# Adaptive-norm hybrid mixer block with LRU, convolution and top-4 mixture of experts

A Trainium2 kernel in Tile, and a series of changes to it. Each change is traced through the code, then its result is given.

`mixer` builds the LRU and convolution branches from weights split into high and low float32r halves, and `router` picks four experts per token and packs the 2,048 assignments into ranked units of at most 256 tokens. `experts` runs `NU` = 39 units in the order of `ORDER`, each in 12 weight pieces: `load` brings a piece into one of five `raw` buffers, `split` divides it over four `wh` and `wl` slots, and `products` multiplies it into the `mmb` banks. During a unit the rows of the next one are located (`mark`, `find`), gathered (`fetch`) and transposed through the `trb` banks (`turn`, `turned`), while `gate` and `gate_turn` carry the activations into `hs`. Registers counted on the chip choose blocks of 128 and 128, 128, or 64 rows, and `finish` scatters the results to `y_d`, which `final` adds up. `experts` follows the written order, and the framework adds waits for each read after write, write after read and write after write on a tile, except between two matmuls or PE transposes, which get queue order only.

## The inputs

The reference program's inputs, by name, type and shape:

~~~text
x: float32 [1, 512, 1024]
c: float32 [1, 1024]
w_ada: float32 [1, 1024, 6144]
b_ada: float32 [1, 6144]
w_in: float32 [1, 1024, 6144]
b_in: float32 [1, 6144]
w_cv_dw: float32 [1, 31, 1024]
b_cv_dw: float32 [1, 1024]
ln_cv_g: float32 [1, 1024]
ln_cv_b: float32 [1, 1024]
w_cv_out: float32 [1, 1024, 1024]
w_lru_conv: float32 [1, 4, 1024]
b_lru_conv: float32 [1, 1024]
w_lru_a: float32 [1, 8, 128, 128]
b_lru_a: float32 [1, 1024]
w_lru_x: float32 [1, 8, 128, 128]
b_lru_x: float32 [1, 1024]
lru_lambda: float32 [1, 1024]
w_lru_out: float32 [1, 1024, 1024]
w_o: float32 [1, 1024, 1024]
b_o: float32 [1, 1024]
ln1_g: float32 [1, 1024]
ln1_b: float32 [1, 1024]
w_router: float32 [1, 1024, 32]
b_router: float32 [1, 32]
w_up: float32 [1, 32, 1024, 2048]
b_up: float32 [1, 32, 2048]
w_down: float32 [1, 32, 1024, 1024]
b_down: float32 [1, 32, 1024]
ln2_g: float32 [1, 1024]
ln2_b: float32 [1, 1024]
~~~

## The kernel

This version passes the check below. Parts that the changes do not touch are left out, as marked.

~~~python
from contextlib import ExitStack
import concourse.bass as bass
import concourse.tile as tile
from concourse import mybir
from concourse._compat import with_exitstack
FT = mybir.dt.float32
FR = mybir.dt.float32r
BF = mybir.dt.bfloat16
I32 = mybir.dt.int32
U32 = mybir.dt.uint32
AF = mybir.ActivationFunctionType
OP = mybir.AluOpType
ET = mybir.EngineType
D = 1024
S = 512
P = 128
NT = S // P
KD = D // P
E = 32
TOPK = 4
CK = 31
LK = 4
EPS = 1e-5
ALPHA = 2.0 ** 0.25
UNIT = 256
NU = 39
NC40 = 40
R_RAW = 5
POOL_AT = 1536
PC = {}
# ... lines 31 to 35 left out
NPC = _n
ROWS = {"c": 0, "b_o": 1, "ln1_g": 2, "ln1_b": 3, "ln2_g": 4, "ln2_b": 5}
def bcast(ap, off, n, parts=P):
    return bass.AP(tensor=ap.tensor, offset=ap.offset + off, ap=[[0, parts], [1, n]])
@with_exitstack
def tile_hybrid_block(ctx, tc, A, out, dbg=None):
    nc = tc.nc
    V, SC, G, PE, SP = nc.vector, nc.scalar, nc.gpsimd, nc.tensor, nc.sync
    dbg = dbg or {}
    const = ctx.enter_context(tc.tile_pool(name="const", bufs=1))
    dram = ctx.enter_context(tc.tile_pool(name="dram", bufs=1, space=bass.MemoryType.DRAM))
    u2_d = dram.tile([S, D], FT, name="u2_d")
    h_d = dram.tile([S, D], FT, name="h_d")
    y_d = dram.tile([TOPK * S, D], FT, name="y_d")
    pc = const.tile([P, NPC], FT, name="pc")
    SP.dma_start(pc, A["pcols"])
    ident = const.tile([P, P], FT, name="ident")
    ones = const.tile([P, P], FT, name="ones")
    V.memset(ones, 1.0)
    jp = const.tile([P, P], I32, name="jp")
    G.iota(jp, pattern=[[1, P]], base=0, channel_multiplier=-1)
    V.tensor_scalar(ident, jp, 0.0, None, op0=OP.is_equal)
    eps = const.tile([P, 1], FT, name="eps")
    V.memset(eps, EPS)
    mod = const.tile([P, 48], FT, name="mod")
    def pcol(name, i, n=1):
        return pc[:, PC[name] + i:PC[name] + i + n]
    R = {}
# ... lines 64 to 66 left out
def mixer(ctx, tc, A, const, dram, pc, pcol, ident, ones, eps, mod, u2_d, h_d, jp, R, dbg):
    nc = tc.nc
    V, SC, G, PE, SP = nc.vector, nc.scalar, nc.gpsimd, nc.tensor, nc.sync
    st = ExitStack()
    main = st.enter_context(tc.tile_pool(name="main", bufs=1))
    mmp = st.enter_context(tc.tile_pool(name="mmp", bufs=5, space=bass.MemoryType.PSUM))
    trp = st.enter_context(tc.tile_pool(name="trp", bufs=2, space=bass.MemoryType.PSUM))
    cst = ExitStack()
    cvp = cst.enter_context(tc.tile_pool(name="cvp", bufs=1))
    def h8(name, dt=FT):
        return main.tile([P, 2048], dt, name=name, tag="h8", bufs=10)
    def t2(name, dt=FT):
        tag, n = {"pr": ("pr", 2), "sg": ("sg", 3), "gb": ("sg", 3), "m": ("sg", 3), "yh": ("yo", 3), "yo": ("yo", 3),
                  "gx": ("yo", 3)}.get(name, ("t2", 2))
        return cvp.tile([P, 512], dt, name=name, tag=tag, bufs=n)
    def cvslot(name):
        return cvp.tile([P, CK - 1 + S], FT, name=name, tag="cv", bufs=10)
    def psum():
        return mmp.tile([P, 512], FT, name="mm")
    late = iter([("ada", i) for i in range(8, 24)])
    def lates(n):
        return [x for _, x in zip(range(n), late)]
    seq = [("ada", 0), ("ada", 4), ("in", 8), ("ada", 1), ("ada", 5), ("in", 9), ("ada", 2), ("ada", 6), ("ada", 3),
           ("ada", 7), ("in", 12), ("in", 13)]
# ... lines 91 to 98 left out
    seq += [("o", i) for i in range(4)]
    at = {x: i for i, x in enumerate(seq)}
    src = {"ada": lambda i: A["w_ada"][256 * i:256 * i + 256, :].rearrange("(a p) k -> p a k", p=P),
           "in": lambda i: A["w_in"][i], "lru": lambda i: A["w_lru"], "lo": lambda i: A["w_lru_out"][i],
           "co": lambda i: A["w_cv_out"][i], "o": lambda i: A["w_o"][i]}
    raws, splits = {}, {}
    lwh = main.tile([P, 2048], FR, name="lwh", tag="lw", bufs=2)
    lwl = main.tile([P, 2048], FR, name="lwl", tag="lw", bufs=2)
    loaded = [0]
    def load_to(n):
        while loaded[0] < min(n, len(seq)):
            kind, i = seq[loaded[0]]
            t = main.tile([P, 2048], FT, name="raw", tag="raw", bufs=3)
            d = t if kind != "ada" else t.rearrange("p (a k) -> p a k", a=2)
            SP.dma_start(d, src[kind](i))
            raws[kind, i] = t
            loaded[0] += 1
    def split(kind, i, hi=None, lo=None):
        if (kind, i) in splits:
            return
        n = at[kind, i]
        load_to(n + 1)
        raw = raws.pop((kind, i))
        if kind == "lru":
            hi, lo = lwh, lwl
        hi = hi if hi is not None else main.tile([P, 2048], FR, name="whi", tag="whi", bufs=2)
        lo = lo if lo is not None else main.tile([P, 2048], FR, name="wlo", tag="wlo", bufs=2)
        SC.copy(hi, raw)
        c = 2048 if kind == "lo" or kind == "in" and (i < 8 or i >= 20) else POOL_AT
        V.tensor_sub(lo[:, :c], raw[:, :c], hi[:, :c])
        if c < 2048:
            G.tensor_sub(lo[:, c:], raw[:, c:], hi[:, c:])
        splits[kind, i] = (hi, lo)
        follow(n)
    def follow(n):
        load_to(n + 4)
        while n + 1 < len(seq) and seq[n + 1][0] == "ada" and seq[n + 1][1] >= 8:
            n += 1
            ada_late(seq[n][1])
            load_to(n + 4)
    def ada(i):
        n = at["ada", i]
        load_to(n + 1)
        w = raws.pop(("ada", i))
        for a in range(2):
            j = 2 * i + a
            wj = w[:, a * D:(a + 1) * D]
            V.scalar_tensor_tensor(wj, wj, 1.0, cs, op0=OP.mult, op1=OP.mult, accum_out=mod[:, j:j + 1])
        load_to(n + 4)
    def ada_late(i):
        w = raws.pop(("ada", i))
        v = w.rearrange("p (a k) -> p a k", a=2)
        G.tensor_mul(v, v, cs[:, None, :].to_broadcast([P, 2, D]))
        for a in range(2):
            wj = w[:, a * D:(a + 1) * D]
            SC.activation(wj, wj, AF.Identity, accum_out=mod[:, 2 * i + a:2 * i + a + 1])
    def mm3(ps, w, x, start, stop):
        (wh, wl), (xh, xl) = w, x
        PE.matmul(ps, wh, xh, start=start, stop=False)
        PE.matmul(ps, wh, xl, start=False, stop=False)
        PE.matmul(ps, wl, xh, start=False, stop=stop)
    def cols(kind, i, j, mv):
        hi, lo = splits[kind, i]
        hi, lo = hi.rearrange("p (k n) -> p k n", k=KD), lo.rearrange("p (k n) -> p k n", k=KD)
        ps = psum()
        c = slice(j * P, (j + 1) * P)
        for k in range(KD):
            (mh, ml) = mv[k // 4]
            mh, ml = mh.rearrange("p (k n) -> p k n", k=4), ml.rearrange("p (k n) -> p k n", k=4)
            mm3(ps, (hi[:, k, c], lo[:, k, c]), (mh[:, k % 4], ml[:, k % 4]), k == 0, k == KD - 1)
        return ps
    cs = cvp.tile([P, D], FT, name="cs")
    cb = h8("cb")
# ... lines 172 to 178 left out
    def norm_stats(x, name):
        bn = const.tile([P, 2, 6], FT, name="bn" + name)
        for a in range(2):
            V.bn_stats(bn[:, a, :], x[:, a * 512:(a + 1) * 512])
        mv = const.tile([P, 4], FT, name="mv" + name)
        V.bn_aggr(mv[:, 0:2], bn.rearrange("p a b -> p (a b)"))
        SC.activation(mv[:, 2:3], mv[:, 1:2], AF.Sqrt, bias=eps)
        V.reciprocal(mv[:, 2:3], mv[:, 2:3])
        V.scalar_tensor_tensor(mv[:, 3:4], mv[:, 0:1], -1.0, mv[:, 2:3], op0=OP.mult, op1=OP.mult)
        return mv[:, 2:3], mv[:, 3:4]
    for T in range(NT):
        x = xs[T // 2][:, (T % 2) * D:(T % 2 + 1) * D]
        r, nb = norm_stats(x, f"x{T}")
        SC.activation(x, x, AF.Identity, bias=nb, scale=r)
    uT = [(h8(f"uh{i}", FR), h8(f"ul{i}", FR)) for i in range(2)]
    def uturn(k):
        V.tensor_add(mod[:, k:k + 1], mod[:, k:k + 1], pcol("b_ada", k))
        V.tensor_scalar(mod[:, 8 + k:9 + k], mod[:, 8 + k:9 + k], pcol("b_ada", 8 + k), 1.0, op0=OP.add, op1=OP.add)
        pt = trp.tile([P, 512], FT, name="tr")
        for T in range(NT):
            PE.transpose(pt[:, T * P:(T + 1) * P], xs[T // 2][:, (T % 2) * D + k * P:(T % 2) * D + (k + 1) * P], ident)
        u = t2("u")
        SC.activation(u, pt, AF.Identity, bias=mod[:, k:k + 1], scale=mod[:, 8 + k:9 + k])
        c = slice((k % 4) * 512, (k % 4 + 1) * 512)
        V.tensor_copy(uT[k // 4][0][:, c], u)
# ... lines 204 to 206 left out
    for i in range(4):
# ... lines 208 to 211 left out
        if i < 2:
            split("in", 8 + i)
    s8 = const.tile([P, 8], FT, name="s8")
    softplus_neg8(nc, const, s8, pcol("lam", 0, 8))
    ns8 = const.tile([P, 8], FT, name="ns8")
# ... lines 217 to 219 left out
    def ahead(kind, i):
        split(kind, i)
        if (kind, i) in nxt and nxt[kind, i][0] not in ("o",):
            split(*nxt[kind, i])
    qd, qp = [], []
    def run(q, n):
        while n and q:
            f = next(q[0], None)
            if f is None:
                q.pop(0)
                continue
            f()
            n -= 1
    yl = {}
    lrug = {}
    def lru_in(g, q=()):
        yb = h8(f"yb{g}")
        for c in (2 * g, 2 * g + 1):
            run(q, 4)
            ahead("in", 8 + c)
            for j in range(2):
# ... lines 241 to 246 left out
                SC.activation(y, zp[:, LK - 1:LK - 1 + S], AF.Identity, bias=pcol("b_lc", t),
                              scale=pcol("w_lc", t * LK + LK - 1))
                for k in range(LK - 1):
                    V.scalar_tensor_tensor(y, zp[:, k:k + S], pcol("w_lc", t * LK + k), y, op0=OP.mult, op1=OP.add)
        lrug[g] = [yb]
    def lru_gate(g, q=()):
        lg = h8(f"lg{g}")
        for c in (2 * g, 2 * g + 1):
            run(q, 4)
            ahead("in", 12 + c)
            for j in range(2):
                t = 2 * c + j
                ps = cols("in", 12 + c, j, uT)
                SC.activation(lg[:, (t % 4) * 512:(t % 4 + 1) * 512], ps, AF.Identity, bias=pcol("b_in", 24 + t))
        lrug[g].append(lg)
# ... lines 262 to 279 left out
    def lru_act(g):
        yb, lg, ga, a = lrug[g]
        for i in range(4):
            t, c = 4 * g + i, slice(i * 512, (i + 1) * 512)
            SC.activation(a[:, c], ga[:, c], AF.Exp, scale=s8[:, t:t + 1])
        for i in range(4):
            t, c = 4 * g + i, slice(i * 512, (i + 1) * 512)
            SC.activation(ga[:, c], ga[:, c], AF.Tanh, scale=ns8[:, t:t + 1])
            q = t2("a2")
            SC.activation(q, a[:, c], AF.Square)
# ... lines 290 to 295 left out
        def head(i):
            t, c = 4 * g + i, slice(i * 512, (i + 1) * 512)
            V.tensor_mul(yb[:, c], yb[:, c], ga[:, c])
            V.tensor_tensor_scan(ga[:, c], a[:, c], yb[:, c], 0.0, op0=OP.mult, op1=OP.add)
            if "lru" in dbg:
                SP.dma_start(dbg["lru"][t * P:(t + 1) * P, :], ga[:, c])
            V.tensor_mul(lg[:, c], ga[:, c], lg[:, c])
        def cut(i):
            if i == 0:
                yl[g] = (h8(f"ylh{g}", FR), h8(f"yll{g}", FR))
            c = slice(i * 512, (i + 1) * 512)
            SC.copy(yl[g][0][:, c], lg[:, c])
            V.tensor_sub(yl[g][1][:, c], lg[:, c], yl[g][0][:, c])
# ... lines 309 to 314 left out
    def conv_ops_dve(t):
        def first():
            acc[t] = cvslot(f"acc{t}")
            SC.activation(acc[t][:, :S], ya[t][:, CK - 1:], AF.Identity, bias=pcol("b_dw", t),
                          scale=pcol("w_dw", t * CK + CK - 1))
        yield first
        for k in range(CK - 1):
            yield lambda k=k: V.scalar_tensor_tensor(acc[t][:, :S], ya[t][:, k:k + S], pcol("w_dw", t * CK + k),
                                                     acc[t][:, :S], op0=OP.mult, op1=OP.add)
    def conv_ops_pool(t):
        def first():
            acc[t] = cvslot(f"acc{t}")
            SC.activation(acc[t][:, :S], ya[t][:, CK - 1:], AF.Identity, bias=pcol("b_dw", t),
                          scale=pcol("w_dw", t * CK + CK - 1))
        yield first
        def tap(k):
            pr = t2("pr")
            SC.activation(pr, ya[t][:, k:k + S], AF.Copy, scale=pcol("w_dw", t * CK + k))
            G.tensor_add(acc[t][:, :S], acc[t][:, :S], pr)
        for k in range(CK - 1):
            yield lambda k=k: tap(k)
    sg = {}
    def cv_gate(c):
        ahead("in", 4 + c)
        for j in range(2):
            ps = cols("in", 4 + c, j, uT)
            sg[2 * c + j] = t2("sg")
            SC.activation(sg[2 * c + j], ps, AF.Sigmoid, bias=pcol("b_in", 8 + 2 * c + j))
    def cv_val(c):
        ahead("in", c)
        for j in range(2):
            t = 2 * c + j
            ps = cols("in", c, j, uT)
            ya[t] = cvslot(f"ya{t}")
            V.memset(ya[t][:, :CK - 1], 0.0)
            V.scalar_tensor_tensor(ya[t][:, CK - 1:], ps, pcol("b_in", t), sg[t], op0=OP.add, op1=OP.mult)
            if t in dve_t:
                qd.append(conv_ops_dve(t))
            else:
                qp.append(conv_ops_pool(t))
# ... lines 355 to 372 left out
    def merge_a(c):
        ahead("in", 16 + c)
        for j in range(2):
            t = 2 * c + j
            if t % 4 == 0:
                gam[t // 4] = h8(f"ga_{t // 4}")
            ps = cols("in", 16 + c, j, uT)
            SC.activation(gam[t // 4][:, (t % 4) * 512:(t % 4 + 1) * 512], ps, AF.Sigmoid, bias=pcol("b_in", 32 + t))
# ... lines 381 to 418 left out
    rs = t2("rs")
    SC.activation(rs, ps, AF.Sqrt, bias=eps, scale=1.0 / D)
    V.reciprocal(rs, rs)
    merge_a(3)
    cvx = [(h8(f"cvh{i}", FR), h8(f"cvl{i}", FR)) for i in range(2)]
    for t in range(8):
        V.tensor_mul(acc[t][:, :S], acc[t][:, :S], rs)
        SC.activation(acc[t][:, :S], acc[t][:, :S], AF.Silu, bias=pcol("lncv_b", t), scale=pcol("lncv_g", t))
        c = slice((t % 4) * 512, (t % 4 + 1) * 512)
        SC.copy(cvx[t // 4][0][:, c], acc[t][:, :S])
# ... lines 429 to 448 left out
    for i in range(4):
        if i < 2:
            split("o", i)
        else:
            split("o", i, h8("woh", FR), h8("wol", FR))
        wo.append(splits["o", i])
    V.tensor_add(mod[:, 16:48], mod[:, 16:48], pcol("b_ada", 16, 32))
# ... lines 456 to 458 left out
    hp = hst.enter_context(tc.tile_pool(name="hp", bufs=1))
    R.update(router(tc, A, const, hp, ident, jp, dbg))
    rA, rB = h8("rA"), h8("rB")
    rC = main.tile([P, 2048], FT, name="rC", tag="raw", bufs=3)
    g1, gb, l1g, l1b = rA[:, :D], rA[:, D:], rB[:, :D], rB[:, D:]
    sc2, sh2 = rC[:, :D], rC[:, D:]
    def row_of(dst, j0):
        for a in range(2):
            pt = trp.tile([P, 512], FT, name="tr")
            for j in range(4):
                PE.transpose(pt[:, j * P:(j + 1) * P], mod[:, j0 + 4 * a + j:j0 + 4 * a + j + 1].to_broadcast([P, P]),
                             ident)
            SC.copy(dst[:, a * 512:(a + 1) * 512], pt)
    SP.dma_start(l1g, bcast(A["rows"], ROWS["ln1_g"] * D, D))
# ... lines 473 to 475 left out
    for T in range(NT):
        if T % 2 == 0:
            x2 = main.tile([P, 2048], FT, name="x2", tag="lw", bufs=2)
# ... lines 479 to 485 left out
    def hproj(T):
        x = xt[T]
        SC.activation(x, x, AF.Copy, scale=ALPHA)
        G.tensor_add(x, x, gb)
        t = hp.tile([P, D], FT, name="t", tag="t", bufs=2)
        for n in range(2):
# ... lines 492 to 499 left out
            V.tensor_mul(t[:, c], ps, g1[:, c])
        return t
    def hnorm(T, t):
        V.tensor_add(t, t, xt[T])
        r, nb = norm_stats(t, f"h{T}")
        SC.activation(t, t, AF.Identity, bias=nb, scale=r)
        V.tensor_mul(t, t, l1g)
        h = hp.tile([P, D], FT, name="h", tag="h", bufs=2)
# ... lines 508 to 511 left out
        r, nb = norm_stats(h, f"u{T}")
        SC.activation(t, h, AF.Identity, bias=nb, scale=r)
        V.tensor_mul(t, t, sc2)
        (V if T > 1 else G).tensor_add(t, t, sh2)
# ... lines 516 to 518 left out
        uu = hp.tile([P, D], FT, name="uu")
        for a in range(2):
            pt = trp.tile([P, 512], FT, name="tr")
            for j in range(4):
                k = 4 * a + j
                PE.transpose(pt[:, j * P:(j + 1) * P], t[:, k * P:(k + 1) * P], ident)
            SC.copy(uu[:, a * 512:(a + 1) * 512], pt)
        ps = trp.tile([P, E], FT, name="lg", tag="lg", bufs=1)
# ... lines 527 to 537 left out
def router(tc, A, keep, const, ident, jp, dbg):
    nc = tc.nc
    V, SC, G, PE, SP = nc.vector, nc.scalar, nc.gpsimd, nc.tensor, nc.sync
    R = {}
    wr = const.tile([P, KD * E], FT, name="wr")
    SP.dma_start(wr, A["w_router"].rearrange("p k e -> p (k e)"))
    br = const.tile([P, E], FT, name="br")
    SP.dma_start(br, bcast(A["b_router"], 0, E))
    ones_b = const.tile([P, P], BF, name="ones_b")
    V.memset(ones_b, 1.0)
    tri_b = const.tile([P, P], BF, name="tri_b")
    V.tensor_scalar(tri_b, jp, 0.0, None, op0=OP.is_gt)
    it = const.tile([P, UNIT], I32, name="it")
    G.iota(it, pattern=[[1, UNIT]], base=1, channel_multiplier=0)
    slot1 = keep.tile([P, UNIT], FT, name="slot1")
    V.tensor_copy(slot1, it)
    num = const.tile([P, NC40], FT, name="num")
    V.tensor_scalar(num, slot1[:, :NC40], -1.0, None, op0=OP.add)
    pi = const.tile([P, 1], I32, name="pi")
    G.iota(pi, pattern=[[1, 1]], base=0, channel_multiplier=1)
    pf = const.tile([P, 1], FT, name="pf")
    V.tensor_copy(pf, pi)
    vid = const.tile([P, 1], FT, name="vid")
    V.tensor_scalar(vid, pf, 32.0, -32.0, op0=OP.is_ge, op1=OP.mult)
    V.tensor_add(vid, vid, pf)
    tok = const.tile([P, NT], FT, name="tok")
    for T in range(NT):
        V.tensor_scalar(tok[:, T:T + 1], pf, float(P * T - TOPK * S), None, op0=OP.add)
    aux = keep.tile([P, NT, NC40, 3], FT, name="aux")
    V.tensor_scalar(aux[:, :, :, 0], tok[:, :, None].to_broadcast([P, NT, NC40]), float(TOPK * S - S), None, op0=OP.add)
    off = keep.tile([P, 2], FT, name="off")
    V.memset(off[:, 0:1], float(S))
    V.memset(off[:, 1:2], float(TOPK * S))
    kp = const.tile([P, TOPK, E], FT, name="kp")
    for k in range(TOPK):
        V.memset(kp[:, k, :], float(k))
    selA = const.tile([P, 64], FT, name="selA")
    selB = const.tile([P, 64], FT, name="selB")
    for sel, a, b, v in ((selA, 0, 64, 0), (selA, 64, 96, -64), (selA, 96, 128, -96),
                         (selB, 64, 96, -32), (selB, 96, 128, -64)):
        V.tensor_scalar(sel[a:b], jp[a:b, :64], float(v), None, op0=OP.is_equal)
    C = const.tile([P, 4 * NC40], FT, name="C")
    V.memset(C, -1.0)
    for a, b, c in ((0, 64, 0), (64, 96, 1), (64, 96, 3), (96, 128, 2), (96, 128, 3)):
        V.tensor_copy(C[a:b, c * NC40:(c + 1) * NC40], num[a:b])
    w64 = const.tile([P, 64], FT, name="w64")
    V.tensor_scalar(w64, slot1[:, :64], -1.0, 64.0, op0=OP.mult, op1=OP.add)
    X = const.tile([P, NT, P], FT, name="X")
    M = const.tile([P, NT, E], BF, name="M")
    m8 = const.tile([P, NT, 8], FT, name="m8")
    oh = const.tile([P, NT, TOPK, E], FT, name="oh")
    ow = const.tile([P, NT, TOPK, E], FT, name="ow")
    def topk(T, ps):
        lg = const.tile([P, E], FT, name=f"lg{T}")
        ix = const.tile([P, 8], FT, name=f"ix{T}")
        iu = const.tile([P, 8], U32, name=f"iu{T}")
        V.tensor_add(lg, ps, br)
        if "logits" in dbg:
            SP.dma_start(dbg["logits"][T * P:(T + 1) * P, :], lg)
        V.max(m8[:, T], lg)
        V.max_index(iu, m8[:, T], lg)
        V.tensor_copy(ix, iu)
# ... lines 600 to 603 left out
    def weights():
        w = const.tile([P, NT, TOPK], FT, name="w4")
        sm = const.tile([P, NT], FT, name="s4")
        V.tensor_sub(w, m8[:, :, :TOPK], m8[:, :, 0:1].to_broadcast([P, NT, TOPK]))
        SC.activation(w, w, AF.Exp)
        V.reduce_sum(sm, w, axis=mybir.AxisListType.X)
        V.reciprocal(sm, sm)
        V.tensor_mul(w, w, sm[:, :, None].to_broadcast([P, NT, TOPK]))
        v, x = (o.rearrange("p t k e -> p (t k) e") for o in (oh, ow))
        V.tensor_mul(x, v, w.rearrange("p t k -> p (t k)")[:, :, None].to_broadcast([P, NT * TOPK, E]))
# ... lines 614 to 617 left out
    def plan(psum, trp, R):
# ... lines 619 to 626 left out
        cnt = const.tile([P, 64], FT, name="cnt")
        key = const.tile([P, 64], FT, name="key")
        V.tensor_scalar(cnt[:, :E], pt[:, :E], float(UNIT), None, op0=OP.min)
        V.tensor_scalar(cnt[:, E:], pt[:, :E], -float(UNIT), 0.0, op0=OP.add, op1=OP.max)
        V.scalar_tensor_tensor(key, cnt, 64.0, w64, op0=OP.mult, op1=OP.add)
        junk = const.tile([P, 64], FT, name="junk64")
        kc = const.tile([P, 2], FT, name="kc")
        rk = const.tile([P, 2], FT, name="rk")
        one64 = const.tile([P, 64], FT, name="one64")
# ... lines 636 to 639 left out
                                   accum_out=rk[a:, i:i + 1])
        P2 = const.tile([P, 4 * NC40], FT, name="P2")
        V.tensor_scalar(P2, C, rk[:, 0:1], None, op0=OP.is_equal)
        V.scalar_tensor_tensor(P2[64:], C[64:], rk[64:, 1:2], P2[64:], op0=OP.is_equal, op1=OP.add)
        pe = psum()
        PE.matmul(pe[0:1, :NC40], vid[0:64], P2[0:64, :NC40], start=True, stop=True)
        eid = keep.tile([1, NC40], I32, name="eid")
        V.tensor_copy(eid, pe[0:1, :NC40])
        nf = const.tile([1, 4], FT, name="nf")
        for i, th in enumerate((0.0, float(P), 64.0)):
            V.scalar_tensor_tensor(junk[0:1], cnt[0:1], th, one64[0:1], op0=OP.is_gt, op1=OP.mult, accum_out=nf[:, i:i + 1])
        ni = keep.tile([1, 4], I32, name="ni")
        V.tensor_copy(ni[:, 0:3], nf[:, 0:3])
        SEL = keep.tile([P, NC40], FR, name="SEL")
        V.tensor_copy(SEL[64:], P2[64:, 3 * NC40:])
        Mf = const.tile([P, NT, E], FT, name="Mf")
        qa = const.tile([P, NT, E], FT, name="qa")
        pos = const.tile([P, NT, E], FT, name="pos")
        V.tensor_copy(Mf, M)
        V.tensor_copy(pos, pp[:, :NT * E].rearrange("p (t e) -> p t e", t=NT))
        V.scalar_tensor_tensor(qa, pos, float(UNIT), Mf, op0=OP.is_lt, op1=OP.mult)
        V.tensor_sub(Mf, Mf, qa)
        V.scalar_tensor_tensor(X[:, :, 0:32], pos, 1.0, qa, op0=OP.add, op1=OP.mult)
        V.scalar_tensor_tensor(X[:, :, 32:64], pos, 1.0 - UNIT, Mf, op0=OP.add, op1=OP.mult)
        weights()
        px = trp.tile([P, 512], FT, name="tr")
        for T in range(NT):
            PE.transpose(px[:, T * P:(T + 1) * P], X[:, T, :], ident)
        XT = const.tile([P, NT * P], FT, name="XT")
        SC.copy(XT, px)
# ... lines 670 to 673 left out
        sv = pS[:, :NT * 3 * NC40].rearrange("p (t c i) -> p t c i", t=NT, c=3)
        pos1 = keep.tile([P, NT, NC40], FT, name="pos1")
        V.tensor_copy(pos1, sv[:, :, 0, :])
        V.scalar_tensor_tensor(aux[:, :, :, 1], sv[:, :, 2, :], float(S), tok[:, :, None].to_broadcast([P, NT, NC40]),
                               op0=OP.mult, op1=OP.add)
        V.tensor_copy(aux[:, :, :, 2], sv[:, :, 1, :])
        R.update(eid=eid, ni=ni, SEL=SEL, pos1=pos1)
    R.update(wr=wr, topk=topk, plan=plan, aux=aux, off=off, slot1=slot1)
    return R
ORDER = [r for j in range(9) for r in (j, 10 + 2 * j, 11 + 2 * j)] + [9]
TAIL = len(ORDER)
ORDER = ORDER + list(range(TAIL, NU))
def experts(tc, A, const, ident, R, u2_d, y_d):
    nc = tc.nc
    V, SC, G, PE, SP = nc.vector, nc.scalar, nc.gpsimd, nc.tensor, nc.sync
    st = ExitStack()
    st.enter_context(tc.manual_schedule())
    pool = st.enter_context(tc.tile_pool(name="moe", bufs=1))
    pps = st.enter_context(tc.tile_pool(name="moep", bufs=1, space=bass.MemoryType.PSUM))
    raw = [pool.tile([P, 2048], FT, name=f"raw{i}") for i in range(R_RAW)]
    NS = 4
    wh = [pool.tile([P, 4, 512], FR, name=f"wh{i}") for i in range(NS)]
    wl = [pool.tile([P, 4, 512], FR, name=f"wl{i}") for i in range(NS)]
    xs = [pool.tile([P, KD, 320], FR, name=f"xs{i}") for i in range(3)]
    hs = [pool.tile([P, KD, 320], FR, name=f"hs{i}") for i in range(2)]
    xg = [pool.tile([P, D], FT, name=f"xg{i}") for i in range(2)]
    yt = [pool.tile([P, D], FT, name=f"yt{i}") for i in range(2)]
    gt = [pool.tile([P, NT, P], FT, name=f"gt{i}") for i in range(2)]
    sm = [pool.tile([P, 4, 256], FT, name=f"sm{i}") for i in range(2)]
    ix = [pool.tile([P, 2], I32, name=f"ix{i}") for i in range(4)]
    wc = [pool.tile([P, 1], FT, name=f"wc{i}") for i in range(4)]
    bm = pool.tile([P, 3 * D], FR, name="bm")
    mmb = [pps.tile([P, 512], FT, name=f"mmb{i}") for i in range(4)]
    trb = [pps.tile([P, 512], FT, name=f"trb{i}") for i in range(3)]
    axb = pps.tile([P, 512], FT, name="axb")
    for i, (c0, c1) in enumerate(((0, 2048), (2048, 3 * D))):
        br, bh = raw[R_RAW - 1 - i][:, :c1 - c0], (wh, wl)[i][NS - 1].rearrange("p k n -> p (k n)")[:, :c1 - c0]
        for a in (64, 96):
            SC.dma_start(br[a:a + 32], A["b_moe"][:, c0:c1])
        SC.copy(bh[96:], br[96:])
        SC.copy(bm[64:96, c0:c1], br[64:96])
        V.tensor_sub(bm[96:, c0:c1], br[96:], bh[96:])
    for i in range(2):
        G.memset(xg[i], 0.0)
    why = "counted on the chip from one-hot rows, so within the bounds"
    n0 = nc.values_load(R["ni"][0:1, 0:1], min_val=0, max_val=NU, skip_runtime_bounds_check_because=why)
    n1 = nc.values_load(R["ni"][0:1, 1:2], min_val=0, max_val=16, skip_runtime_bounds_check_because=why)
    m64 = nc.values_load(R["ni"][0:1, 2:3], min_val=0, max_val=31, skip_runtime_bounds_check_because=why)
    ids = {}
    def expert_id(i):
        if i not in ids:
            r = ORDER[i]
            ids[i] = nc.values_load(R["eid"][0:1, r:r + 1], engines=(ET.SP,), min_val=0, max_val=E - 1,
                                    skip_runtime_bounds_check_because=why)
        return ids[i]
    def group(h):
        return (h // 2, h % 2) if h < 8 else (4 + h % 2, (h - 8) // 2)
    def load(n):
        i, h = divmod(n, 12)
        if i >= NU:
            return
        g, a = group(h)
        w = A["w_up"][bass.ds(expert_id(i), 1), g, a] if g < 4 else A["w_down"][bass.ds(expert_id(i), 1), g - 4, a]
        SP.dma_start(raw[n % R_RAW], w.rearrange("o p n -> (o p) n"))
    def split(n):
        if n >= NU * 12:
            return
        r = raw[n % R_RAW]
        h, l = (w[n % NS].rearrange("p k n -> p (k n)") for w in (wh, wl))
        SC.copy(h, r)
        V.tensor_sub(l[:, :POOL_AT], r[:, :POOL_AT], h[:, :POOL_AT])
        G.tensor_sub(l[:, POOL_AT:], r[:, POOL_AT:], h[:, POOL_AT:])
    def xi(i, b):
        return 2 if b else i % 2
    def ii(i, b):
        return 2 * b + i % 2
    def mark(i, b):
        r = ORDER[i]
        V.tensor_tensor(gt[b], R["slot1"][:, None, b * P:(b + 1) * P].to_broadcast([P, NT, P]),
                        R["pos1"][:, :, r:r + 1].to_broadcast([P, NT, P]), op=OP.is_equal)
    def find(i, b):
        for T in range(NT):
            PE.matmul(axb[:, 0:3], gt[b][:, T, :], R["aux"][:, T, ORDER[i], :], start=T == 0, stop=T == NT - 1)
    def fetch(i, b):
        j = ii(i, b)
        V.tensor_add(ix[j], axb[:, 0:2], R["off"])
        V.tensor_copy(wc[j], axb[:, 2:3])
        G.indirect_dma_start(out=xg[b], out_offset=None, in_=u2_d[:, :],
                             in_offset=bass.IndirectOffsetOnAxis(ap=ix[j][:, 0:1], axis=0),
                             bounds_check=S - 1, oob_is_err=False)
    def turn(i, b, a, t):
        for k in range(4):
            PE.transpose(trb[t][:, k * P:(k + 1) * P], xg[b][:, (4 * a + k) * P:(4 * a + k + 1) * P], ident)
    def turned(i, b, a, t):
        x, c = xs[xi(i, b)], slice(4 * a, 4 * a + 4)
        v = trb[t].rearrange("p (k n) -> p k n", k=4)
        SC.copy(x[:, c, 64:192], v)
        V.tensor_sub(x[:, c, 192:320], v, x[:, c, 64:192])
        if not b:
            G.tensor_copy(x[:, c, 0:64], x[:, c, 192:256])
    def bank(B, g, b):
        return mmb[(2 * (g % 2) + b) if len(B) == 2 else g % 4]
    def products(i, B, h):
        g, half = group(h)
        n = 12 * i + h
        w1, w2 = wh[n % NS], wl[n % NS]
        for b, m in enumerate(B):
            ps = bank(B, g, b)
            x = xs[xi(i, b)] if g < 4 else hs[b]
            for k in range(4):
                kk = 4 * half + k
                first, last = half == 0 and k == 0, half == 1 and k == 3
                if last:
                    PE.matmul(ps[:m], R["SEL"][64:, ORDER[i]:ORDER[i] + 1].to_broadcast([64, m]),
                              bm[64:, g * 512:(g + 1) * 512], start=False, stop=False)
                if m == P:
# ... lines 790 to 792 left out
                else:
                    PE.matmul(ps, x[:, kk, 0:P], w1[:, k, :], start=first, stop=False)
                    PE.matmul(ps, x[:, kk, 0:P], w2[:, k, :], start=False, stop=last)
    def total(B, g, b):
        ps = bank(B, g, b)
        if B[b] == P:
            return ps
        f = sm[1 - b][:64].rearrange("p c n -> p (c n)")[:, (g % 2) * 512:(g % 2 + 1) * 512]
        SC.copy(f, ps[64:])
        V.tensor_add(f, ps[:64], f)
        return f
    def gate(B, g, b):
        m = B[b]
        v = total(B, g, b)
        gl, li, sg, ac = (sm[b][:m, c] for c in range(4))
        V.tensor_scalar(gl, v[:, 0:256], 7.0, None, op0=OP.min)
        SC.activation(sg, gl, AF.Sigmoid, scale=1.702)
        V.tensor_scalar(li, v[:, 256:512], -7.0, 7.0, op0=OP.max, op1=OP.min)
        V.scalar_tensor_tensor(li, li, 1.0, gl, op0=OP.add, op1=OP.mult)
        V.tensor_mul(ac, li, sg)
    def gate_turn(B, g, b):
        m = B[b]
        for k in range(2):
            PE.transpose(trb[b][:, k * P:k * P + m], sm[b][:m, 3, k * P:(k + 1) * P], ident[:m, :m])
    def gate_turned(B, g, b):
        m = B[b]
        v = trb[b][:, :2 * P].rearrange("p (k n) -> p k n", k=2)[:, :, :m]
        c = slice(2 * g, 2 * g + 2)
        lo = 0 if m < P else 192
        SC.copy(hs[b][:, c, 64:64 + m], v)
        V.tensor_sub(hs[b][:, c, lo:lo + m], v, hs[b][:, c, 64:64 + m])
    def finish(i, B, g, b):
        m, c = B[b], slice((g - 4) * 512, (g - 3) * 512)
        SC.activation(yt[b][:m, c], total(B, g, b), AF.Copy, scale=wc[ii(i, b)][:m])
        if g == 5:
            G.indirect_dma_start(out=y_d[:, :], out_offset=bass.IndirectOffsetOnAxis(ap=ix[ii(i, b)][:m, 1:2], axis=0),
                                 in_=yt[b][:m], in_offset=None, bounds_check=TOPK * S - 1, oob_is_err=False)
    def unit(i, B):
        q = i + 1
        nq = 0 if q >= NU else 2 if ORDER[q] < 16 else 1
        blocks = range(len(B))
        TURN = (4, 6, 8, 9) if B == (64,) else (3, 5, 7, 9)
        for h in range(12):
            products(i, B, h)
            if h in TURN:
                for b in blocks:
                    gate_turn(B, TURN.index(h), b)
            for b in range(nq):
                if h == 3 + b:
                    find(q, b)
                if h in (10, 11):
                    turn(q, b, h - 10, (2, 0)[b])
            split(12 * i + h + NS - 1)
            load(12 * i + h + NS - 1 + R_RAW)
            for b in blocks:
                if h in TURN:
                    gate_turned(B, TURN.index(h), b)
                if h in (2, 4, 6, 8):
                    gate(B, (h - 2) // 2, b)
                if h == 11:
                    finish(i, B, 4, b)
            for b in range(nq):
                if h == 1 + b:
                    mark(q, b)
                if h == 3 + b:
                    fetch(q, b)
                if h in (10, 11):
                    turned(q, b, h - 10, (2, 0)[b])
        for b in blocks:
            finish(i, B, 5, b)
    for n in range(R_RAW):
        load(n)
    for b in range(2):
        mark(0, b)
        find(0, b)
        fetch(0, b)
    for n in range(NS - 1):
        split(n)
        load(n + R_RAW)
    for b in range(2):
        for a in range(2):
            turn(0, b, a, a)
            turned(0, b, a, a)
    def either(i, kinds):
        reg, B = kinds[0]
        if reg is None:
            return unit(i, B)
        with tc.If(reg > ORDER[i]) as cmp:
            unit(i, B)
        with cmp.Else():
            either(i, kinds[1:])
    for i in range(NU):
        r = ORDER[i]
        expert_id(min(i + 1, NU - 1))
        kinds = [(n1, (P, P))] * (r < 16) + [(m64, (P,))] * (r < 31) + [(None, (64,))]
        if i < TAIL:
            either(i, kinds)
        else:
# ... lines 891 to 893 left out
def final(tc, A, const, ident, eps, mod, h_d, y_d, out):
    nc = tc.nc
    V, SC, G, PE, SP = nc.vector, nc.scalar, nc.gpsimd, nc.tensor, nc.sync
    with tc.tile_pool(name="fin", bufs=1) as pool, tc.tile_pool(name="finp", bufs=2, space=bass.MemoryType.PSUM) as pps:
        g2 = pool.tile([P, D], FT, name="g2")
        lg = pool.tile([P, D], FT, name="lg")
        lb = pool.tile([P, D], FT, name="lb")
        SC.dma_start(lg, bcast(A["rows"], ROWS["ln2_g"] * D, D))
        SC.dma_start(lb, bcast(A["rows"], ROWS["ln2_b"] * D, D))
        for a in range(2):
            pt = pps.tile([P, 512], FT, name="tr")
            for j in range(4):
                PE.transpose(pt[:, j * P:(j + 1) * P], mod[:, 40 + 4 * a + j:41 + 4 * a + j].to_broadcast([P, P]), ident)
            SC.copy(g2[:, a * 512:(a + 1) * 512], pt)
        hs, ys = [], []
        for T in range(NT):
            h = pool.tile([P, D], FT, name=f"h{T}")
            SC.dma_start(h, h_d[T * P:(T + 1) * P, :])
            hs.append(h)
        for T in range(NT):
            y = pool.tile([P, TOPK, D], FT, name=f"y{T}")
            SP.dma_start(y, y_d.rearrange("(k t p) d -> t p k d", k=TOPK, p=P)[T])
            ys.append(y)
        for T in range(NT):
# ... lines 918 to 923 left out
            bn = pool.tile([P, 2, 6], FT, name=f"bn{T}")
            for a in range(2):
                V.bn_stats(bn[:, a, :], h[:, a * 512:(a + 1) * 512])
            mv = pool.tile([P, 4], FT, name=f"mv{T}")
# ... lines 928 to 934 left out
def softplus_neg8(nc, pool, out, lam):
    V, SC = nc.vector, nc.scalar
    n = out.shape[1]
    t = [pool.tile([P, n], FT, name=f"sp{i}") for i in range(6)]
    V.tensor_scalar(t[0], lam, -1.0, None, op0=OP.mult)
    V.tensor_max(t[1], t[0], lam)
    SC.activation(t[2], t[1], AF.Exp, scale=-1.0)
    V.tensor_scalar(t[3], t[2], 2.0, None, op0=OP.add)
    V.reciprocal(t[3], t[3])
# ... lines 944 to 950 left out
    V.tensor_mul(t[5], t[5], t[3])
    V.tensor_scalar(t[0], t[0], 0.0, None, op0=OP.max)
    V.scalar_tensor_tensor(out, t[5], 2.0, t[0], op0=OP.mult, op1=OP.add)
    V.tensor_scalar(out, out, -8.0, None, op0=OP.mult)
def layout(inputs):
    import numpy as np
    a = {k: np.asarray(v) for k, v in inputs.items()}
    def colmajor(v):
        return np.ascontiguousarray(v.reshape(-1, P).T)
    def pieces(w, n):
        k, m = w.shape
        return np.ascontiguousarray(w.reshape(KD, P, m // n, n).transpose(2, 1, 0, 3)).reshape(m // n, P, KD * n)
    dw = a["w_cv_dw"][0].reshape(CK, 8, P).transpose(2, 1, 0).reshape(P, 8 * CK)
    lc = a["w_lru_conv"][0].reshape(LK, 8, P).transpose(2, 1, 0).reshape(P, 8 * LK)
# ... lines 965 to 973 left out
    c = np.ascontiguousarray
    return {
        "x": c(a["x"][0]), "pcols": c(pcols), "rows": c(rows), "w_ada": c(a["w_ada"][0].T),
        "w_in": pieces(a["w_in"][0], 256), "w_lru": c(lru), "w_lru_out": pieces(a["w_lru_out"][0], 256),
# ... lines 978 to 982 left out
def kernel(**inputs):
# ... lines 984 to 989 left out
    aps = {k[3:-5]: nc.dram_tensor(k, v.shape, mybir.dt.from_np(v.dtype), kind="ExternalInput").ap()
           for k, v in arrays.items()}
    out = nc.dram_tensor("out_0_dram", (S, D), FT, kind="ExternalOutput").ap()
    with _tile.TileContext(nc) as tc:
        tile_hybrid_block(tc, aps, out)
    r = _run(nc, [arrays], core_ids=[0])
    return r.results[0]["out_0_dram"].reshape(1, S, D)
~~~

## The check

Each version is built for the chip and then run in the instruction-level simulator with its race detector on. The run must end, and the outputs must be finite and agree with the reference within bounds. A version can fail by a data race (a PSUM bank conflict among them), a semaphore race, a deadlock, NaN or inf, wrong values, a read of memory that it has not written, or a refusal by the build. The simulator fills memory that was never written with NaN and refuses most reads of bytes that still belong to an earlier tile. Tile gives a tile its slot at its first write; tiles of one tag take their slots in the order in which the code first writes them, while other ready work may be reordered; a deadlock over slots is found when the kernel is built.

## Change 1, to the kernel above

~~~diff
--- before.py
+++ after.py
@@ -704,8 +704,8 @@
     wc = [pool.tile([P, 1], FT, name=f"wc{i}") for i in range(4)]
     bm = pool.tile([P, 3 * D], FR, name="bm")
     mmb = [pps.tile([P, 512], FT, name=f"mmb{i}") for i in range(4)]
-    trb = [pps.tile([P, 512], FT, name=f"trb{i}") for i in range(3)]
-    axb = pps.tile([P, 512], FT, name="axb")
+    trb = [pps.tile([P, 512], FT, name=f"trb{i}") for i in range(4)]
+    axb = trb[3]
     for i, (c0, c1) in enumerate(((0, 2048), (2048, 3 * D))):
         br, bh = raw[R_RAW - 1 - i][:, :c1 - c0], (wh, wl)[i][NS - 1].rearrange("p k n -> p (k n)")[:, :c1 - c0]
         for a in (64, 96):
@@ -761,12 +761,12 @@
         G.indirect_dma_start(out=xg[b], out_offset=None, in_=u2_d[:, :],
                              in_offset=bass.IndirectOffsetOnAxis(ap=ix[j][:, 0:1], axis=0),
                              bounds_check=S - 1, oob_is_err=False)
-    def turn(i, b, a, t):
+    def turn(i, b, a):
         for k in range(4):
-            PE.transpose(trb[t][:, k * P:(k + 1) * P], xg[b][:, (4 * a + k) * P:(4 * a + k + 1) * P], ident)
-    def turned(i, b, a, t):
+            PE.transpose(trb[(2, 0)[b] + a][:, k * P:(k + 1) * P], xg[b][:, (4 * a + k) * P:(4 * a + k + 1) * P], ident)
+    def turned(i, b, a):
         x, c = xs[xi(i, b)], slice(4 * a, 4 * a + 4)
-        v = trb[t].rearrange("p (k n) -> p k n", k=4)
+        v = trb[(2, 0)[b] + a].rearrange("p (k n) -> p k n", k=4)
         SC.copy(x[:, c, 64:192], v)
         V.tensor_sub(x[:, c, 192:320], v, x[:, c, 64:192])
         if not b:
@@ -804,26 +804,27 @@
     def gate(B, g, b):
         m = B[b]
         v = total(B, g, b)
-        gl, li, sg, ac = (sm[b][:m, c] for c in range(4))
-        V.tensor_scalar(gl, v[:, 0:256], 7.0, None, op0=OP.min)
+        V.tensor_scalar(sm[b][:m, 0], v[:, 0:256], 7.0, None, op0=OP.min)
+        V.tensor_scalar(sm[b][:m, 1], v[:, 256:512], -7.0, 7.0, op0=OP.max, op1=OP.min)
+    def gated(B, g, b):
+        gl, li, sg, ac = (sm[b][:B[b], c] for c in range(4))
         SC.activation(sg, gl, AF.Sigmoid, scale=1.702)
-        V.tensor_scalar(li, v[:, 256:512], -7.0, 7.0, op0=OP.max, op1=OP.min)
         V.scalar_tensor_tensor(li, li, 1.0, gl, op0=OP.add, op1=OP.mult)
         V.tensor_mul(ac, li, sg)
     def gate_turn(B, g, b):
         m = B[b]
         for k in range(2):
-            PE.transpose(trb[b][:, k * P:k * P + m], sm[b][:m, 3, k * P:(k + 1) * P], ident[:m, :m])
+            PE.transpose(trb[b or g % 2 * (len(B) == 1)][:, k * P:k * P + m], sm[b][:m, 3, k * P:(k + 1) * P], ident[:m, :m])
     def gate_turned(B, g, b):
         m = B[b]
-        v = trb[b][:, :2 * P].rearrange("p (k n) -> p k n", k=2)[:, :, :m]
+        v = trb[b or g % 2 * (len(B) == 1)][:, :2 * P].rearrange("p (k n) -> p k n", k=2)[:, :, :m]
         c = slice(2 * g, 2 * g + 2)
         lo = 0 if m < P else 192
         SC.copy(hs[b][:, c, 64:64 + m], v)
         V.tensor_sub(hs[b][:, c, lo:lo + m], v, hs[b][:, c, 64:64 + m])
-    def finish(i, B, g, b):
+    def finish(i, B, g, b, v):
         m, c = B[b], slice((g - 4) * 512, (g - 3) * 512)
-        SC.activation(yt[b][:m, c], total(B, g, b), AF.Copy, scale=wc[ii(i, b)][:m])
+        SC.activation(yt[b][:m, c], v, AF.Copy, scale=wc[ii(i, b)][:m])
         if g == 5:
             G.indirect_dma_start(out=y_d[:, :], out_offset=bass.IndirectOffsetOnAxis(ap=ix[ii(i, b)][:m, 1:2], axis=0),
                                  in_=yt[b][:m], in_offset=None, bounds_check=TOPK * S - 1, oob_is_err=False)
@@ -838,28 +839,40 @@
                 for b in blocks:
                     gate_turn(B, TURN.index(h), b)
             for b in range(nq):
-                if h == 3 + b:
+                if h == 3 + 2 * b:
                     find(q, b)
-                if h in (10, 11):
-                    turn(q, b, h - 10, (2, 0)[b])
+                if h in (9 + b, 10 + b):
+                    turn(q, b, h - 9 - b)
+            fold = {}
+            for b in blocks:
+                if h in (2, 4, 6, 8):
+                    gate(B, (h - 2) // 2, b)
+                if h == 11:
+                    fold[b] = total(B, 4, b)
+            for b in blocks:
+                if h - 1 in TURN[:3]:
+                    gate_turned(B, TURN.index(h - 1), b)
+            for b in range(nq):
+                if h == 4 + 2 * b:
+                    fetch(q, b)
+                if h - 1 in (9 + b, 10 + b):
+                    turned(q, b, h - 10 - b)
             split(12 * i + h + NS - 1)
             load(12 * i + h + NS - 1 + R_RAW)
             for b in blocks:
-                if h in TURN:
-                    gate_turned(B, TURN.index(h), b)
                 if h in (2, 4, 6, 8):
-                    gate(B, (h - 2) // 2, b)
+                    gated(B, (h - 2) // 2, b)
+                if h == TURN[3]:
+                    gate_turned(B, 3, b)
                 if h == 11:
-                    finish(i, B, 4, b)
+                    finish(i, B, 4, b, fold[b])
             for b in range(nq):
                 if h == 1 + b:
                     mark(q, b)
-                if h == 3 + b:
-                    fetch(q, b)
-                if h in (10, 11):
-                    turned(q, b, h - 10, (2, 0)[b])
+        if nq == 2:
+            turned(q, 1, 1)
         for b in blocks:
-            finish(i, B, 5, b)
+            finish(i, B, 5, b, total(B, 5, b))
     for n in range(R_RAW):
         load(n)
     for b in range(2):
@@ -871,8 +884,8 @@
         load(n + R_RAW)
     for b in range(2):
         for a in range(2):
-            turn(0, b, a, a)
-            turned(0, b, a, a)
+            turn(0, b, a)
+            turned(0, b, a)
     def either(i, kinds):
         reg, B = kinds[0]
         if reg is None:
~~~

This makes `axb` an alias of a fourth `trb` bank, gives every `turn` its own bank, splits `gate` into `gate` and `gated`, and moves `find`, `fetch`, `turned` and most `gate_turned` calls to other steps. Two things are to be checked: whether each `trb` bank is read out before its next writer, and whether `gate_turned` fills the `hs` columns before `products` reads them.

A two-block unit transposes into `trb[0]` and `trb[1]` at steps 3, 5, 7 and 9 and reads them at 4, 6, 8 and 9. A `(64,)` unit transposes at 4, 6, 8 and 9 and reads at 5, 7, 9 and 9. There group 3 is transposed at step 9 before group 2 is read, but `g % 2` puts group 2 in `trb[0]` and group 3 in `trb[1]`.

`turn` fills banks 2 and 3 at steps 9 and 10, read at 10 and 11, and banks 0 and 1 at 10 and 11, read at 11 and after the loop. `find` writes `trb[3]` at 3 and 5 and `fetch` reads it at 4 and 6, before `turn` takes it at 10. Every bank is read before its next writer.

`products` needs `hs` columns 0 to 3 at step 8 and 4 to 7 at step 10. Groups 0 and 1 are in place by step 6, or 7 in a `(64,)` unit, and groups 2 and 3 by step 9. In each step `gate_turn` stands before `gated`, so it reads the previous product.

Verdict: it passes the check.

Result: the version passed the check.

## Change 2, to the kernel above

~~~diff
--- before.py
+++ after.py
@@ -735,9 +735,7 @@
         g, a = group(h)
         w = A["w_up"][bass.ds(expert_id(i), 1), g, a] if g < 4 else A["w_down"][bass.ds(expert_id(i), 1), g - 4, a]
         SP.dma_start(raw[n % R_RAW], w.rearrange("o p n -> (o p) n"))
-    def split(n):
-        if n >= NU * 12:
-            return
+    def split(n, at=1536):
         r = raw[n % R_RAW]
         h, l = (w[n % NS].rearrange("p k n -> p (k n)") for w in (wh, wl))
         SC.copy(h, r)
~~~

This removes the early return of `split` for pieces past the last unit and gives `split` a parameter `at` with default 1536. Two things are to be checked: whether every `raw` buffer that `split` reads for `n >= NU * 12` holds written data, and whether the `wh` and `wl` slots it then writes are no longer needed by the last unit's `products`.

`unit` calls `split(12 * i + h + NS - 1)`, so only `i` = 38 goes past the end: `n` is 468, 469 and 470 at `h` = 9, 10 and 11. These read `raw[3]`, `raw[4]` and `raw[0]`. `load` keeps its own `if i >= NU` return, so the buffers still hold pieces 463, 464 and 465, loaded at step 11 of unit 37 and steps 0 and 1 of unit 38. The reads find written data.

The three calls write slots `n % NS` = 0, 1 and 2 of `wh` and `wl`. Those held pieces 464, 465 and 466, which `products` multiplies at steps 8, 9 and 10. Within a step `products` stands before `split`, so each slot has had its last reader when the extra write comes, and the write-after-read wait keeps that order. Piece 467, multiplied at step 11, is in slot 3, which stays untouched.

The parameter `at` is not read by the body, which still uses `POOL_AT`, also 1536. The last unit multiplies pieces 456 to 467 only, so the extra halves feed nothing.

Verdict: it passes the check.

Result: the version passed the check.

## Change 3, to the kernel above

~~~diff
--- before.py
+++ after.py
@@ -680,9 +680,10 @@
         R.update(eid=eid, ni=ni, SEL=SEL, pos1=pos1)
     R.update(wr=wr, topk=topk, plan=plan, aux=aux, off=off, slot1=slot1)
     return R
-ORDER = [r for j in range(9) for r in (j, 10 + 2 * j, 11 + 2 * j)] + [9]
+FULL = 10
+ORDER = [r for j in range(7) for r in (j, FULL + 3 * j, FULL + 3 * j + 1, FULL + 3 * j + 2)] + list(range(7, FULL))
 TAIL = len(ORDER)
-ORDER = ORDER + list(range(TAIL, NU))
+ORDER = ORDER + list(range(TAIL, NU)) + list(range(FULL, 16))
 def experts(tc, A, const, ident, R, u2_d, y_d):
     nc = tc.nc
     V, SC, G, PE, SP = nc.vector, nc.scalar, nc.gpsimd, nc.tensor, nc.sync
@@ -703,9 +704,11 @@
     ix = [pool.tile([P, 2], I32, name=f"ix{i}") for i in range(4)]
     wc = [pool.tile([P, 1], FT, name=f"wc{i}") for i in range(4)]
     bm = pool.tile([P, 3 * D], FR, name="bm")
+    both = pool.tile([P, 64], FT, name="both")
+    V.tensor_add(both, ident[:, :64], ident[:, 64:])
     mmb = [pps.tile([P, 512], FT, name=f"mmb{i}") for i in range(4)]
-    trb = [pps.tile([P, 512], FT, name=f"trb{i}") for i in range(3)]
-    axb = pps.tile([P, 512], FT, name="axb")
+    trb = [pps.tile([P, 512], FT, name=f"trb{i}") for i in range(4)]
+    axb = trb[3]
     for i, (c0, c1) in enumerate(((0, 2048), (2048, 3 * D))):
         br, bh = raw[R_RAW - 1 - i][:, :c1 - c0], (wh, wl)[i][NS - 1].rearrange("p k n -> p (k n)")[:, :c1 - c0]
         for a in (64, 96):
~~~

This rebuilds `ORDER` around `FULL = 10` with a later `TAIL` and six appended entries, adds a tile `both`, and makes `axb` the fourth `trb` bank. Two things are to be checked: whether the entries of `ORDER` that the `NU` units use name each rank exactly once, and whether `trb[3]` is used by `find` and `fetch` alone.

The comprehension runs `j` from 0 to 6 and gives ranks 0 to 6 and 10 to 30; `list(range(7, FULL))` adds 7, 8 and 9. That makes `TAIL` 31, and `range(TAIL, NU)` supplies 31 to 38. Positions 0 to 38 hold each rank once. The six extra entries sit at positions 39 to 44, past every unit, past the `q >= NU` test and past the return in `load`.

Expert, token slots, bias column and block kind all go through `ORDER[i]`, so a new order moves whole units. Positions 28 to 30 now go through `either`, whose list ends in `(None, (64,))`, so each has a branch. Ranks 28 to 30 now come before `TAIL` and always run; an empty one leaves `axb` at 0, so `off` alone puts its indices past both `bounds_check` limits.

`gate_turn` indexes `trb[b]` with `b` 0 or 1. `turn` receives `(2, 0)[b]` in `unit` and `a`, 0 or 1, at start-up. Index 3 is left to `find` and `fetch` through `axb`. Four `mmb` and four `trb` tiles of 2 KiB take the 8 banks that PSUM has. `both` is computed from the written `ident`, costs 256 bytes a partition and feeds no unit.

Verdict: it passes the check.

Result: the version passed the check.

## Change 4, to the kernel above

~~~diff
--- before.py
+++ after.py
@@ -646,10 +646,10 @@
         eid = keep.tile([1, NC40], I32, name="eid")
         V.tensor_copy(eid, pe[0:1, :NC40])
         nf = const.tile([1, 4], FT, name="nf")
-        for i, th in enumerate((0.0, float(P), 64.0)):
+        for i, th in enumerate((0.0, float(P + 64), float(P), 64.0)):
             V.scalar_tensor_tensor(junk[0:1], cnt[0:1], th, one64[0:1], op0=OP.is_gt, op1=OP.mult, accum_out=nf[:, i:i + 1])
         ni = keep.tile([1, 4], I32, name="ni")
-        V.tensor_copy(ni[:, 0:3], nf[:, 0:3])
+        V.tensor_copy(ni, nf)
         SEL = keep.tile([P, NC40], FR, name="SEL")
         V.tensor_copy(SEL[64:], P2[64:, 3 * NC40:])
         Mf = const.tile([P, NT, E], FT, name="Mf")
~~~

This counts a fourth threshold, `P + 64`, in second position among those in `nf`, and copies all four columns of `nf` to `ni`. Two things are to be checked: whether the columns of `ni` that `experts` loads as `n1` and `m64` hold the counts above `P` and above 64, and whether every column of `nf` is written before the copy reads it.

The loop now puts thresholds 0, 192, 128 and 64 into columns 0 to 3 of `nf`, and `V.tensor_copy(ni, nf)` keeps that order. `experts` still loads `n1` from column 1 and `m64` from column 2. So `n1` counts the units above 192 tokens and `m64` those above 128, yet `kinds` pairs them with `(P, P)` and `(P,)`.

`either` compares these counts with ranks, the largest unit first. A unit of 65 to 128 tokens has a rank of at least `m64`, so `reg > ORDER[i]` is false and it runs as `(64,)`; one of 129 to 192 runs as `(P,)`. The 2,048 assignments average 64 over 32 experts, so units of 65 to 192 tokens are to be expected. With `m` = 64, `finish` scatters only `yt[b][:m]`, and the tokens in slots 65 and up get no row of `y_d`.

The second place holds: `accum_out=nf[:, i:i + 1]` writes all four columns before the copy. The fault surfaces where `final` loads every row of `y_d` into `y`: the skipped rows are memory that was never written, which is NaN.

Verdict: it produces NaN or inf.

Result: the version produced NaN or inf.

~~~text
NonfiniteError: y_d_62 has 4096 nan elements, 0.78125%
~~~

## Change 5, to the kernel above

~~~diff
--- before.py
+++ after.py
@@ -813,10 +813,10 @@
     def gate_turn(B, g, b):
         m = B[b]
         for k in range(2):
-            PE.transpose(trb[b][:, k * P:k * P + m], sm[b][:m, 3, k * P:(k + 1) * P], ident[:m, :m])
+            PE.transpose(trb[b or g % 2 * (len(B) == 1)][:, k * P:k * P + m], sm[b][:m, 3, k * P:(k + 1) * P], ident[:m, :m])
     def gate_turned(B, g, b):
         m = B[b]
-        v = trb[b][:, :2 * P].rearrange("p (k n) -> p k n", k=2)[:, :, :m]
+        v = trb[b or g % 2 * (len(B) == 1)][:, :2 * P].rearrange("p (k n) -> p k n", k=2)[:, :, :m]
         c = slice(2 * g, 2 * g + 2)
         lo = 0 if m < P else 192
         SC.copy(hs[b][:, c, 64:64 + m], v)
~~~

This makes `gate_turn` and `gate_turned` alternate between `trb[0]` and `trb[1]` by group in one-block units, leaving two-block units on `trb[b]`. Two things are to be checked: whether `trb[0]` and `trb[1]` are free of unread `turn` data whenever `gate_turn` writes them, and whether both functions select the same bank for every `B`, `g` and `b`.

In this kernel each `turn` has its `turned` in the same step. `unit` turns the next rows at steps 10 and 11, using `trb[2]` for block 0 and `trb[0]` for block 1, and the start-up calls use `trb[0]` and `trb[1]` with each `turned` directly after its `turn`. `gate_turn` runs at steps in `TURN`, which are 3, 5, 7, 9 or 4, 6, 8, 9. So when it writes, the last `turn` data of the previous unit was read at step 11, and the next is not written until step 10. Each `gate_turned` also stands in its own `gate_turn` step, so a bank is read before the following group.

Both functions carry the expression `b or g % 2 * (len(B) == 1)`. With two blocks the comparison is `False`, the product is 0, and the index is `b`, 0 or 1. With one block `b` is 0 and the index is `g % 2`: 0, 1, 0, 1 for groups 0 to 3. Writer and reader receive the same `B`, `g` and `b` from `unit`, so they name the same bank, and the read-after-write wait on that tile orders them.

Verdict: it passes the check.

Result: the version passed the check.
